# A change to a kernel

A Trainium2 kernel in raw Bass for eight cores. Each change is traced through the code before it is run; then its result is given, and at the end why.

## The inputs

From the reference program:

~~~python
D_MODEL = 1024
BATCH = 1
SEQ = 1024
DEPTH = 1
CONV_CH = D_MODEL
CONV_WIDTH = 31
HEAD_DIM = 128
HEADS_PER_GROUP = 4
ATTN_GROUPS = ((128, 1), (512, 4), (2048, 16))
N_GROUPS = len(ATTN_GROUPS)
N_ATTN_HEADS = HEADS_PER_GROUP * N_GROUPS
ATTN_WIDTH = N_ATTN_HEADS * HEAD_DIM
ATTN_OUT_WIDTH = HEADS_PER_GROUP * HEAD_DIM
BLOCK = 128
D_FF = 2816
EPS = 1e-6
IN_WIDTH = 2 * CONV_CH + 3 * ATTN_WIDTH + 2 * D_MODEL
kernel_name = "hybrid_conformer_dilated_attn_block"
_drawn_inputs = setup_inputs
def setup_inputs(seed: int = 0) -> dict:
    key = jax.random.key(seed)
    ks = jax.random.split(key, 24)
    def w(k, shape, fan_in):
        return jax.random.normal(k, shape, jnp.float32) * (fan_in ** -0.5)
    def gain(k, shape):
        return 1.0 + 0.02 * jax.random.normal(k, shape, jnp.float32)
    def small(k, shape):
        return 0.02 * jax.random.normal(k, shape, jnp.float32)
    Lr = DEPTH
    return {
        "x": jax.random.normal(ks[0], (BATCH, SEQ, D_MODEL), jnp.float32),
        "ffn1_norm": gain(ks[1], (Lr, D_MODEL)),
        "ffn1_w_gate": w(ks[2], (Lr, D_MODEL, D_FF), D_MODEL),
        "ffn1_w_up": w(ks[3], (Lr, D_MODEL, D_FF), D_MODEL),
        "ffn1_w_down": w(ks[4], (Lr, D_FF, D_MODEL), D_FF),
        "mix_norm": gain(ks[5], (Lr, D_MODEL)),
        "w_in": w(ks[6], (Lr, D_MODEL, IN_WIDTH), D_MODEL),
        "conv_dw_kernel": w(ks[7], (Lr, CONV_WIDTH, CONV_CH), CONV_WIDTH),
        "conv_dw_bias": small(ks[8], (Lr, CONV_CH)),
        "conv_ln_gain": gain(ks[9], (Lr, CONV_CH)),
        "conv_ln_bias": small(ks[10], (Lr, CONV_CH)),
        "conv_w_out": w(ks[11], (Lr, CONV_CH, D_MODEL), CONV_CH),
        "attn_w_out": w(ks[12], (Lr, ATTN_OUT_WIDTH, D_MODEL), ATTN_OUT_WIDTH),
        "w_o": w(ks[13], (Lr, D_MODEL, D_MODEL), D_MODEL),
        "ffn2_norm": gain(ks[14], (Lr, D_MODEL)),
        "ffn2_w_gate": w(ks[15], (Lr, D_MODEL, D_FF), D_MODEL),
        "ffn2_w_up": w(ks[16], (Lr, D_MODEL, D_FF), D_MODEL),
        "ffn2_w_down": w(ks[17], (Lr, D_FF, D_MODEL), D_FF),
        "final_norm": gain(ks[18], (D_MODEL,)),
    }
def setup_inputs(seed=0):
    import zlib
    import numpy as np
    out = dict(_drawn_inputs(seed))
    spreads = {}
    factors = {'ffn1_norm': 6.014,
     'mix_norm': 6.257,
     'conv_dw_bias': 34.26,
     'conv_ln_gain': 172.755,
     'conv_ln_bias': 177.68,
     'ffn2_norm': 28.902,
     'final_norm': 24.284}
    for name, (base, spread) in spreads.items():
        noise = np.random.default_rng([zlib.crc32(name.encode()), seed]).standard_normal(out[name].shape)
        drawn = base * np.exp(spread * noise) if base else spread * noise
        out[name] = __import__('jax').numpy.asarray(drawn.astype(out[name].dtype))
    for name, factor in factors.items():
        out[name] = (out[name] * factor).astype(out[name].dtype)
    return out
~~~

## The kernel

This version passes the check below. Parts that the changes do not touch are left out, as marked.

~~~python
from contextlib import ExitStack
import numpy as np
import concourse.bass as bass
from concourse import mybir
F32 = mybir.dt.float32
F32R = mybir.dt.float32r
ALU = mybir.AluOpType
ACT = mybir.ActivationFunctionType
AXX = mybir.AxisListType.X
CORES = 8
P = 128
SEQ = 1024
D_MODEL = 1024
KT = D_MODEL // P
D_FF = 2816
FT = D_FF // P
TAPS = 31
CONV_STEPS = KT * TAPS
SLOTS = 4
GROUPS = 3
DILATION = (1, 4, 16)
SCALE = float(P) ** -0.5
EPS = 1e-6
MASKED = 1e30
WINDOW = 2 * P
OWN = 3 * P
TOKENS = 704
PART = TOKENS // 2
NEAR = 320
NEAR_EACH = 192
CONV_FROM = 48
CONV_EACH = NEAR_EACH - CONV_FROM
SPAN = ((NEAR, TOKENS), (P, 4 * P), (0, 4 * P))
BLOCKS = tuple((hi - lo) // P for lo, hi in SPAN)
KEYS = sum(hi - lo for lo, hi in SPAN)
KEY_AT = (0, 384, 768, KEYS)
TOKEN_BLOCKS = (0, P, 2 * P, 3 * P, NEAR, NEAR + P, NEAR + 2 * P)
FIRST_BLOCK = (4, 1, 0)
OWN_BLOCK = 3
CHUNKS = (4, 2, 4, 4, 4, 4)
PLAIN = CHUNKS[0]
FIRST_TILE = tuple(sum(CHUNKS[:c]) for c in range(len(CHUNKS)))
GRANULE = 512
RING = 10
STAGE = 7
G_TILE, G_DOWN, LOADS = [], [], []
D_TILE, D_DOWN = [], []
_g = 0
for _c, _n in enumerate(CHUNKS):
    for _i in range(_n):
        G_TILE.append(_g)
        D_TILE.append(len(LOADS))
        _w = STAGE if _c else 4
        LOADS.append((_g, _w))
        _g += _w
    G_DOWN.append(_g)
    D_DOWN.append(len(LOADS))
    for _ in range(2):
        LOADS.append((_g, 4))
        _g += 4
G_END = _g
N_LOADS = len(LOADS)
LANDED = []
for _d, (_, _w) in enumerate(LOADS):
    _n = 32 if _w == STAGE else 16
    LANDED.append(_n + (LANDED[_d - 2] if _d >= 2 else 0))
F_OPS = []
for _d, (_g, _w) in enumerate(LOADS):
    _down = [_c for _c in range(len(CHUNKS)) if _d - D_DOWN[_c] in (0, 1)]
    _wide = CHUNKS[_down[0]] * P if _down else GRANULE
    _at = 0 if _w == STAGE else 3
    _first = 0
    while _first < _w:
        _n = min(2, _w - _first, RING - (_g + _first) % RING)
        if _first % 2:
            _n = 1
        F_OPS.append((_d, _at + _first, _g + _first, _n, _wide))
        _first += _n
FF2 = (512,) * 5 + (256,)
WO_ORDER = ((0, 0), (1, 0), (0, 1), (1, 1), (2, 0), (2, 1), (3, 0), (3, 1))
WO_LAST = tuple(WO_ORDER.index((j, 1)) for j in range(4))
_next = 0
def _take(n):
    global _next
    _next += n
    return _next - n
S_V, S_K = [()] * GROUPS, [0] * GROUPS
S_V[2] = (_take(1), _take(1), _take(1))
S_U = _take(2 * KT)
S_V[2] += (_take(1),)
S_Q = [_take(4) for _ in range(GROUPS)]
for _g in (2, 1, 0):
    S_K[_g] = _take(4)
for _g in (1, 0):
    S_V[_g] = tuple(_take(1) for _ in range(4))
S_GATES = _take(2 * KT)
S_ATTN = _take(SLOTS)
S_CONV = _take(KT)
S_WO = _take(KT)
S_UP2, S_DOWN2 = [], []
for _n in range(len(FF2) + 1):
    if _n < len(FF2):
        S_UP2.append(_take(KT if FF2[_n] == 512 else KT // 2))
    if _n >= 1:
        S_DOWN2.append(_take(FF2[_n - 1] // P))
N_SLABS = _next
N_DMAS = N_SLABS // 2
SLAB = 1024
N_RAW = 3
N_W = RING // 2
EXTRA_FROM = ((S_V[0][3] + N_W) // 2 + N_RAW, (S_CONV + N_W) // 2 + N_RAW + 2, (S_WO + N_W) // 2 + N_RAW + 3)
EXTRA_SLOTS = ((3, 4), (5,), (6, 7, 8))
SLOT, LAST_IN_SLOT, LOAD_NUMBER = [], [], []
_free = list(range(N_RAW))
for _d in range(N_DMAS):
    for _at, _slots in zip(EXTRA_FROM, EXTRA_SLOTS):
        if _d == _at:
            _free = list(_slots) + _free
    _slot = _free.pop(0)
    _free.append(_slot)
    _before = [_e for _e in range(_d) if SLOT[_e] == _slot]
    SLOT.append(_slot)
    LAST_IN_SLOT.append(_before[-1] if _before else None)
    LOAD_NUMBER.append(len(_before) + 1)
N_SLOTS = N_RAW + sum(len(_slots) for _slots in EXTRA_SLOTS)
X_BEFORE = (0, 4, 6, 7)
V_NORM1, V_MIX, V_NORM2, V_LNG, V_LNB, V_DWB = range(0, 48, 8)
V_TAPS = 48
N_VEC = V_TAPS + KT * TAPS
C_IDENT, C_MEAN = 0, P
N_CONST = 2 * P
N_SLOPES = SLOTS * GROUPS
BANK_USES, B_TILE, B_DOWN = [], [], []
for _c, _n in enumerate(CHUNKS):
    for _i in range(FIRST_TILE[_c], FIRST_TILE[_c] + _n):
        B_TILE.append(len(BANK_USES))
        if _i < PLAIN:
            BANK_USES += [("gate", _i)] * 2 + [("up", _i)] * 2
            if _i == 0:
                BANK_USES += [("mean", 0)] * 2
        else:
            BANK_USES += [(_what, _i - PLAIN) for _what in ("P6", "P1", "P7", "P5", "P4")]
    B_DOWN.append(len(BANK_USES))
    for _j in range(KT):
        BANK_USES += [("down", KT * _c + _j)] * 2
BANK_FROM = len(BANK_USES) % 8
N_DOWN1 = KT * len(CHUNKS)
FORM_T1, FORM_T3, FORM_T2, FORM_B21, FORM_T4, FORM_B11, FORM_B22 = range(7)
UNITS = [("q", 1), ("q", 2), ("q_t", 1), ("q", 3), ("q_t", 2), ("q_t", 3)] + [("k", _n + 1) for _n in range(SLOTS * GROUPS)]
Q_UNIT, Q_T_UNIT, K_UNIT = (0, 1, 3), (2, 4, 5), 6
def build_block(nc, x_in, w_slabs, vecs, consts, slopes_in, dists, final_gain, out):
    with ExitStack() as ctx:
        def alloc(name, shape, dt=F32, scope=ctx):
            return scope.enter_context(nc.sbuf_tensor(name, shape, dt))
        def sem(name):
            return ctx.enter_context(nc.semaphore(name))
        raw = alloc("raw", [P, 2 * STAGE, GRANULE])
        w_hi = alloc("w_hi", [P, RING, GRANULE], F32R)
        w_lo = alloc("w_lo", [P, RING, GRANULE], F32R)
        vec = alloc("vec", [P, N_VEC])
        const = alloc("const", [P, N_CONST])
        ident = const[:, C_IDENT:C_IDENT + P]
        mean_ones = const[:, C_MEAN:C_MEAN + P]
        slopes = alloc("slopes", [P, N_SLOPES])
        eps = alloc("eps", [P, 1])
        scores_odd = alloc("scores_odd", [P, KEYS])
        rstd = scores_odd[:, 0:TOKENS]
        tok_rstd = alloc("tok_rstd", [P, len(TOKEN_BLOCKS)])
        neg_max = alloc("neg_max", [P, SLOTS])
        denom = alloc("denom", [P, SLOTS])
        row_sq = alloc("row_sq", [P, 2, 2])
        row_rstd = alloc("row_rstd", [P, 2])
        with ExitStack() as model:
            h_hi = alloc("h_hi", [P, KT, TOKENS], F32R, model)
            h_lo = alloc("h_lo", [P, KT, TOKENS], F32R, model)
            t_hi = alloc("t_hi", [P, 3, 4, PART], F32R, model)
            t_lo = alloc("t_lo", [P, 3, 4, PART], F32R, model)
        with ExitStack() as attention:
            p_t = alloc("p_t", [P, KEYS], F32, attention)
            gates = alloc("gates", [P, 2, D_MODEL], F32, attention)
            a_hi = alloc("a_hi", [P, SLOTS, P], F32R, attention)
            a_lo = alloc("a_lo", [P, SLOTS, P], F32R, attention)
            n_hi = alloc("n_hi", [P, KT, P], F32R, attention)
            n_lo = alloc("n_lo", [P, KT, P], F32R, attention)
            late_raw = alloc("late_raw", [P, 2, 2 * SLAB], F32, attention)
            alloc("attention_rest", [P, 2 * KT * TOKENS - KEYS - 2 * D_MODEL - 2 * SLOTS * P - 2 * KT * P - 4 * SLAB], F32,
                  attention)
            v_tok = [alloc(f"v_tok{g}", [P, BLOCKS[g], SLOTS * P], F32, attention) for g in range(GROUPS)]
            x_own = alloc("x_own", [P, D_MODEL], F32, attention)
            dist = alloc("dist", [P, KEYS], F32, attention)
            y = alloc("y", [P, KT, P], F32, attention)
        with ExitStack() as second:
            last_raw = alloc("last_raw", [P, 3, 2 * SLAB], F32, second)
            alloc("attention_place", [P, 2 * KT * TOKENS - 6 * SLAB], F32, second)
            f2_hi = alloc("f2_hi", [P, FT, P], F32R, second)
            f2_lo = alloc("f2_lo", [P, FT, P], F32R, second)
            alloc("x_own_place", [P, sum(BLOCKS) * SLOTS * P + D_MODEL - 2 * FT * P], F32, second)
            later_raw = alloc("later_raw", [P, 2 * SLAB], F32, second)
        alloc("h_place", [P, 2 * KT * TOKENS + 24 * PART])
        with ExitStack() as ffn1:
            x_t = alloc("x_t", [P, KT, TOKENS], F32, ffn1)
            f_hi = alloc("f_hi", [P, max(CHUNKS), TOKENS], F32R, ffn1)
            f_lo = alloc("f_lo", [P, max(CHUNKS), TOKENS], F32R, ffn1)
            squares2 = alloc("squares2", [P, 2, TOKENS], F32, ffn1)
            gbuf, hid = squares2[:, 0], squares2[:, 1]
            acc = alloc("acc", [P, TOKENS], F32, ffn1)
            half_sum = acc[:, :].rearrange("p (h t) -> p h t", h=2)
        with ExitStack() as mixer:
            with ExitStack() as convolution:
                z = alloc("z", [P, KT, 2, CONV_EACH], F32, convolution)
            with ExitStack() as squares:
                y_square = alloc("y_square", [P, KT, P], F32, squares)
            alloc("z_place", [P, KT, 2, CONV_EACH], F32, mixer)
            with ExitStack() as gating:
                u_gate = alloc("u_gate", [P, 2, 2 * CONV_EACH], F32, gating)
                u_val = alloc("u_val", [P, 2, 2 * CONV_EACH], F32, gating)
            with ExitStack() as queries:
                q_tok = alloc("q_tok", [P, 2, SLOTS * P], F32, queries)
            scores_even = alloc("scores_even", [P, KEYS], F32, mixer)
            s_buf = (scores_even, scores_odd)
            ln_rstd = alloc("ln_rstd", [P, P], F32, mixer)
            k_t = [alloc(f"k_t{g}", [P, SLOTS, BLOCKS[g] * P], F32, mixer) for g in range(GROUPS)]
            q_t = [alloc(f"q_t{g}", [P, SLOTS, P], F32, mixer) for g in range(GROUPS)]
            own_hi = alloc("own_hi", [P, KT, P], F32R, mixer)
            own_lo = alloc("own_lo", [P, KT, P], F32R, mixer)
        with ExitStack() as last:
            mix_a = alloc("mix_a", [P, D_MODEL], F32, last)
            mix = alloc("mix", [P, D_MODEL], F32, last)
            m_hi = alloc("m_hi", [P, KT, P], F32R, last)
            m_lo = alloc("m_lo", [P, KT, P], F32R, last)
            x2 = alloc("x2", [P, D_MODEL], F32, last)
            h2_hi = alloc("h2_hi", [P, KT, P], F32R, last)
            h2_lo = alloc("h2_lo", [P, KT, P], F32R, last)
            g2 = alloc("g2", [P, 2, 512], F32, last)
            f2 = alloc("f2", [P, 2, 512], F32, last)
            gain_row = alloc("gain_row", [P, D_MODEL], F32, last)
            sq_row = alloc("sq_row", [P, 512], F32, last)
        ps = ctx.enter_context(nc.psum_tensor("ps", [P, 8, 512], F32))
        def pair(b):
            return ps[:, b % 8:b % 8 + 2, 0:PART]
        def part_bank(b):
            return ps[:, b % 8, 0:PART]
        def bank(n):
            return ps[:, (n + BANK_FROM) % 8, :]
        def parts(ap):
            return ap.rearrange("p (h t) -> p h t", h=2)
        def conv_columns(ap):
            return ap[:, NEAR:TOKENS].rearrange("p (s j) -> p s j", s=2)[:, :, CONV_FROM:NEAR_EACH]
        def two(ap):
            return ap.rearrange("p (s j) -> p s j", s=2)
        def quarter(b):
            return bank(b)[:, 0:2 * P]
        SET_A, SET_B = (7, 0, 1), (2, 3, 4)
        SCORE_BANKS = (SET_A, SET_A, SET_B, SET_A)
        WEIGHT_BANKS = (SET_A, SET_B, SET_A, SET_B)
        LN_BANK = 4
        U_BANK = ((4, 5), (6, 7))
        VALUE_BANKS = ((4, 5, 6), (6, 2, 3), (0, 1, 2, 3))
        GATE_BANKS, YA_BANKS = (5, 6), (0, 1)
        YC_BANK, TURN_BANK, WO_BANK = (5, 6, 7, 2), (3, 4, 3, 4), (0, 1, 5, 6)
        HIDDEN_BANKS, DOWN_BANKS = ((7, 2), (0, 1)), (5, 6)
        slab_loaded = [sem(f"slab_loaded{i}") for i in range(N_SLOTS)]
        first_landed = sem("first_landed")
        load_landed = [sem(f"load_landed{i}") for i in range(2)]
        granule_rounded, granule_split, granule_used = sem("granule_rounded"), sem("granule_split"), sem("granule_used")
        sums_made, product_ready = sem("sums_made"), sem("product_ready")
        p1_kept, u2_made, u3_made, c22_made, t5_made, c21_made, first_gate, w_made = (
            sem("p1_kept"), sem("u2_made"), sem("u3_made"), sem("c22_made"), sem("t5_made"), sem("c21_made"), sem("first_gate"),
            sem("w_made"))
        first_act, second_act = sem("first_act"), sem("second_act")
        normed, t1_made, t3_made, t2_made, t4_made = (
            sem("normed"), sem("t1_made"), sem("t3_made"), sem("t2_made"), sem("t4_made"))
        form_rounded, form_ready = sem("form_rounded"), sem("form_ready")
        slab_rounded, slab_split, slab_used = sem("slab_rounded"), sem("slab_split"), sem("slab_used")
        vec_loaded, const_loaded, slopes_loaded = sem("vec_loaded"), sem("const_loaded"), sem("slopes_loaded")
        dist_loaded, gain_loaded = sem("dist_loaded"), sem("gain_loaded")
        eps_made, table_loaded = sem("eps_made"), sem("table_loaded")
        x_loaded = [sem(f"x_loaded{d}") for d in range(KT)]
        prep_rounded, prep_ready = sem("prep_rounded"), sem("prep_ready")
        squared, square_added = sem("squared"), sem("square_added")
        mean_ready, rooted, rstd_ready = sem("mean_ready"), sem("rooted"), sem("rstd_ready")
        gate_ready, gate_scaled, gate_act, gate_weighted = (
            sem("gate_ready"), sem("gate_scaled"), sem("gate_act"), sem("gate_weighted"))
        up_ready, hid_made, f_rounded, f_ready = sem("up_ready"), sem("hid_made"), sem("f_rounded"), sem("f_ready")
        down_ready, down_added = sem("down_ready"), sem("down_added")
        x_turned, x_own_made = sem("x_turned"), sem("x_own_made")
        u_ready, u_scaled, u_gated, z_made = sem("u_ready"), sem("u_scaled"), sem("u_gated"), sem("z_made")
        conv_step = sem("conv_step")
        v_ready, v_made, k_ready, k_made = sem("v_ready"), sem("v_made"), sem("k_ready"), sem("k_made")
        own_made = sem("own_made")
        q_ready, q_made, q_turned, q_t_made = sem("q_ready"), sem("q_made"), sem("q_turned"), sem("q_t_made")
        y_mean_ready, y_centred, y_squared = sem("y_mean_ready"), sem("y_centred"), sem("y_squared")
        y_var_ready, y_rooted, y_inverted, y_scaled = (
            sem("y_var_ready"), sem("y_rooted"), sem("y_inverted"), sem("y_scaled"))
        y_biased, y_act, n_rounded, n_ready = sem("y_biased"), sem("y_act"), sem("n_rounded"), sem("n_ready")
        gates_ready, gates_kept, gates_act = sem("gates_ready"), sem("gates_kept"), sem("gates_act")
        scores_ready, biased, max_made, max_negated = (
            sem("scores_ready"), sem("biased"), sem("max_made"), sem("max_negated"))
        exp_made, denom_inverted, p_ready = sem("exp_made"), sem("denom_inverted"), sem("p_ready")
        p_turned, p_t_made = sem("p_turned"), sem("p_t_made")
        o_ready, a_rounded, a_ready = sem("o_ready"), sem("a_rounded"), sem("a_ready")
        yc_ready, yc_gated, ya_ready, ya_gated, mixed = (
            sem("yc_ready"), sem("yc_gated"), sem("ya_ready"), sem("ya_gated"), sem("mixed"))
        m_turned, m_rounded, m_ready = sem("m_turned"), sem("m_rounded"), sem("m_ready")
        wo_ready, x2_made, x2_turned, h2_rounded, h2_ready = (
            sem("wo_ready"), sem("x2_made"), sem("x2_turned"), sem("h2_rounded"), sem("h2_ready"))
        row_squared, row_summed, row_rooted, row_inverted = (
            sem("row_squared"), sem("row_summed"), sem("row_rooted"), sem("row_inverted"))
# ... lines 309 to 315 left out
        def flat(ap):
            return ap.rearrange("p a b -> p (a b)")
# ... lines 318 to 326 left out
        def raw_slab(s):
            return raw_slot(s // 2)[:, s % 2 * SLAB:(s % 2 + 1) * SLAB]
        def ring_slab(w, s):
            at = (G_END + 2 * s) % RING
            return flat(w[:, at:at + 2, :])
        def staged(d, first, n, wide=GRANULE):
            at = STAGE * (d % 2) + first
            return raw[:, at:at + n, 0:wide]
        def ringed(w, g, n, wide=GRANULE):
            return w[:, g % RING:g % RING + n, 0:wide]
        def spare(d):
            return flat(staged(d, 0, 3))[:, 0:4 * PART].rearrange("p (k t) -> p k t", k=4)
        first_part, second_part = slice(0, PART), slice(PART, TOKENS)
        def form(n, hi, t):
            if n in (FORM_T1, FORM_T2, FORM_T3):
                at = {FORM_T1: 0, FORM_T2: 1, FORM_T3: 2}[n]
                return t[:, at]
            k, part = {FORM_B11: (0, first_part), FORM_T4: (0, second_part), FORM_B21: (4, first_part),
                       FORM_B22: (4, second_part)}[n]
            return hi[:, k:k + 4, part]
        def form_hi(n):
            return form(n, h_hi, t_hi)
        def form_lo(n):
            return form(n, h_lo, t_lo)
        row_temp = squares2[:, :, :].rearrange("p a (h t) -> p (a h) t", h=2)
        def form_temp(n):
            if n == FORM_B11:
                return row_temp
            return spare({FORM_T1: 0, FORM_T3: 1, FORM_T2: 0, FORM_B21: 1, FORM_T4: 0, FORM_B22: 1}[n])
# ... lines 356 to 362 left out
                sp.dma_start(x_t[:, d], x_in[d]).then_inc(x_loaded[d], 16)
            for d in range(1, N_LOADS):
                if d < len(X_BEFORE):
                    sp.wait_ge(x_loaded[X_BEFORE[d]], 16)
                if d == 2:
                    sp.dma_start(const[:, :], consts).then_inc(const_loaded, 16)
                if d >= 2:
                    sp.wait_ge(granule_split, sum(LOADS[d - 2]))
                if LOADS[d][1] == STAGE:
                    if d == D_TILE[PLAIN]:
                        sp.wait_ge(form_ready, FORM_T4 + 1)
                    elif d == D_TILE[PLAIN] + 1:
                        sp.wait_ge(form_ready, FORM_B22 + 1)
                    sp.dma_start(flat(staged(d, 1, 1)), w_slabs[d][:, 0:GRANULE]).then_inc(load_landed[d % 2], 16)
                    sp.dma_start(flat(staged(d, 4, 3)), w_slabs[d][:, GRANULE:4 * GRANULE]).then_inc(load_landed[d % 2], 16)
                else:
                    sp.dma_start(flat(staged(d, 3, 4)), w_slabs[d]).then_inc(load_landed[d % 2], 16)
                if d == 4:
                    sp.dma_start(slopes[:, :], slopes_in).then_inc(slopes_loaded, 16)
            for d in range(N_DMAS):
                if d < N_RAW:
                    sp.wait_ge(granule_split, sum(LOADS[min(N_LOADS - 2 + d, N_LOADS - 1)]))
                else:
                    if d == EXTRA_FROM[0]:
                        sp.wait_ge(v_ready, sum(BLOCKS))
                    if d == EXTRA_FROM[1]:
                        sp.wait_ge(n_ready, 1)
                    if d == EXTRA_FROM[2]:
                        sp.wait_ge(yc_gated, 4)
                        sp.wait_ge(ya_gated, 2)
                    if LAST_IN_SLOT[d] is not None:
                        sp.wait_ge(slab_split, 2 * LAST_IN_SLOT[d] + 2)
                sp.dma_start(raw_slot(d), w_slabs[N_LOADS + d]).then_inc(slab_loaded[SLOT[d]], 16)
                if d == 2 * N_RAW:
                    sp.wait_ge(product_ready, 7 * (FT - PLAIN))
                    sp.dma_start(dist[:, :], dists).then_inc(dist_loaded, 16)
            for h in range(2):
                sp.wait_ge(final_made[h], 1)
                sp.dma_start(out[:, h * 512:(h + 1) * 512], mix[:, h * 512:(h + 1) * 512]).then_inc(out_stored, 16)
            sp.wait_ge(out_stored, 32)
        @block.gpsimd
        def _(pool):
            p = nc.gpsimd
            def add_squares(n):
                for i in range(KT):
                    pool.wait_ge(squared, KT * n + i + 1)
                    if i == 0:
                        if n:
                            pool.wait_ge(mean_ready, 1)
                            pool.wait_ge(w_made, FT - PLAIN)
                        p.tensor_copy(acc[:, :], squares2[:, i % 2]).then_inc(square_added, 1)
                    else:
                        pool.wait_ge(square_added, KT * n + i)
                        p.tensor_tensor(acc[:, :], acc[:, :], squares2[:, i % 2], ALU.add).then_inc(square_added, 1)
            add_squares(0)
            add_squares(1)
            pool.wait_ge(prep_ready, 2 * KT)
            pool.wait_ge(rstd_ready, 3)
            own = slice(OWN, OWN + P)
            p.tensor_copy(own_hi[:, :, :], h_hi[:, :, own].bitcast(F32)).then_inc(own_made, 1)
            p.tensor_copy(own_lo[:, :, :], h_lo[:, :, own].bitcast(F32)).then_inc(own_made, 1)
            for i in range(KT):
                pool.wait_ge(u_gated, i + 1)
                pool.wait_ge(u_scaled, 2 * i + 2)
                p.tensor_tensor(z[:, i].rearrange("p s j -> p (s j)"), u_val[:, i % 2], u_gate[:, i % 2],
                                ALU.mult).then_inc(z_made, 1)
            pool.wait_ge(y_scaled, 1)
            for i in range(KT):
                p.tensor_scalar(y[:, i, :], y[:, i, :], vec[:, V_LNG + i:V_LNG + i + 1], vec[:, V_LNB + i:V_LNB + i + 1],
                                ALU.mult, ALU.add).then_inc(y_biased, 1)
            pool.wait_ge(o_ready, SLOTS)
            pool.wait_ge(gates_ready, 4)
            pool.dma_start(gain_row[:, :], final_gain.to_broadcast([P, D_MODEL])).then_inc(gain_loaded, 16)
            for j in range(4):
                at = slice(j * 256, (j + 1) * 256)
                pool.wait_ge(ya_gated, j // 2 + 1)
                pool.wait_ge(yc_gated, j + 1)
                p.tensor_tensor(mix[:, at], mix[:, at], mix_a[:, at], ALU.add).then_inc(mixed, 1)
        @block.tensor
        def _(pe):
            def products(dst, left, right, start, stop):
                first = pe.matmul(dst, left[0], right[0], start=start, stop=False)
                pe.matmul(dst, left[0], right[1], start=False, stop=False)
                return first, pe.matmul(dst, left[1], right[0], start=False, stop=stop)
            def weights(s, cols):
                return ring_slab(w_hi, s)[:, cols], ring_slab(w_lo, s)[:, cols]
            def cols(k, width=P):
                return slice(k * width, (k + 1) * width)
            def opened(s, first, before=1):
                first.then_inc(slab_used if s else granule_used, before)
            def wait_bank(b):
                if b >= 8:
                    what, n = BANK_USES[b - 8]
                    freed = {"gate": gate_scaled, "up": hid_made, "down": down_added, "mean": rooted, "P6": u2_made,
                             "P1": first_gate, "P7": u3_made, "P5": w_made, "P4": c21_made}[what]
                    pe.wait_ge(freed, n + 1)
            def both_parts(b, g, k, moving, start, stop):
                hi, lo = w_hi[:, g % RING, cols(k)], w_lo[:, g % RING, cols(k)]
                m_hi, m_lo = moving
                dst = [pair(b)[:, h] for h in range(2)]
                part = [cols(h, PART) for h in range(2)]
                first = None
                for h in range(2):
                    at = pe.matmul(dst[h], hi, m_hi[:, part[h]], start=start, stop=False)
                    first = first or at
                    pe.matmul(dst[h], hi, m_lo[:, part[h]], start=False, stop=False)
                for h in range(2):
                    end = pe.matmul(dst[h], lo, m_hi[:, part[h]], start=False, stop=stop)
                return first, end
            def statistics(n, dst):
                pe.wait_ge(const_loaded, 16)
                pe.wait_ge(square_added, KT * (n + 1))
                for h in range(2):
                    end = pe.matmul(dst(h), mean_ones, acc[:, cols(h, PART)], start=True, stop=True)
                return end
            for k0 in range(0, KT, 4):
                for w, done in enumerate((gate_ready, up_ready)):
                    g = 2 * w + k0 // 4
                    pe.wait_ge(granule_split, 2 * w + 2)
                    for k in range(k0, k0 + 4):
                        pe.wait_ge(prep_ready, k + 1)
                        _, end = both_parts(B_TILE[0] + 2 * w, g, k % 4, (h_hi[:, k], h_lo[:, k]), k == 0, k == KT - 1)
                    if k0 + 4 == KT:
                        end.then_inc(done, 1)
            statistics(0, lambda h: pair(B_TILE[0] + 4)[:, h]).then_inc(mean_ready, 1)
            def plain_tile(i):
                for w, done in enumerate((gate_ready, up_ready)):
                    b = B_TILE[i] + 2 * w
                    wait_bank(b)
                    for k in range(KT):
                        g = G_TILE[i] + 2 * w + k // 4
                        pe.wait_ge(granule_split, g + 1)
                        first, end = both_parts(b, g, k % 4, (h_hi[:, k], h_lo[:, k]), k == 0, k == KT - 1)
                        if k % 4 == 0:
                            first.then_inc(granule_used, 4 if g == 4 else 1)
                    end.then_inc(done, 1)
            def product(dst, g, n, start, stop):
                pe.wait_ge(granule_split, g + 1)
                pe.wait_ge(form_ready, n + 1)
                m_hi, m_lo = form_hi(n), form_lo(n)
                for k in range(4):
                    hi, lo = w_hi[:, g % RING, cols(k)], w_lo[:, g % RING, cols(k)]
                    at = pe.matmul(dst, hi, m_hi[:, k], start=start and k == 0, stop=False)
                    if k == 0:
                        at.then_inc(granule_used, 1)
                    pe.matmul(dst, hi, m_lo[:, k], start=False, stop=False)
                    end = pe.matmul(dst, lo, m_hi[:, k], start=False, stop=stop and k == 3)
                end.then_inc(product_ready, 1)
            def seven_products(i):
                g, b, n = G_TILE[i], B_TILE[i], i - PLAIN
                wait_bank(b)
                product(part_bank(b), g, FORM_T2, True, True)
                wait_bank(b + 1)
                product(part_bank(b + 1), g + 1, FORM_B11, True, True)
                wait_bank(b + 2)
                product(part_bank(b + 2), g + 2, FORM_T3, True, True)
                wait_bank(b + 3)
                product(part_bank(b + 3), g + 3, FORM_T1, True, True)
                wait_bank(b + 4)
                product(part_bank(b + 4), g + 4, FORM_T4, True, True)
                pe.wait_ge(p1_kept, n + 1)
                product(part_bank(b + 1), g + 5, FORM_B21, True, True)
                pe.wait_ge(t5_made, n + 1)
                product(part_bank(b + 3), g + 6, FORM_B22, True, True)
            def early(n):
                return 3 if n == 2 else 2
            def down_part(c, j, first_f, end_f):
                n, b, g = CHUNKS[c], B_DOWN[c] + 2 * j, G_DOWN[c] + j
                if first_f == 0:
                    wait_bank(b)
                    pe.wait_ge(granule_split, g + 1)
                for f in range(first_f, end_f):
                    pe.wait_ge(f_ready, FIRST_TILE[c] + f + 1)
                    first, end = both_parts(b, g, f, (f_hi[:, f], f_lo[:, f]), f == 0, f == n - 1)
                    if f == (n - 1 if 1 <= j < early(n) else 0):
                        first.then_inc(granule_used, 1)
                if end_f == n:
                    end.then_inc(down_ready, 1)
            for c, n in enumerate(CHUNKS):
                for i in range(max(1, FIRST_TILE[c]), FIRST_TILE[c] + n):
                    if i < PLAIN:
                        plain_tile(i)
                    else:
                        seven_products(i)
                for j in range(early(n)):
                    down_part(c, j, 0, n - 1)
                for j in range(early(n)):
                    down_part(c, j, n - 1, n)
                for j in range(early(n), KT):
                    down_part(c, j, 0, n)
            def value_slab(g, j, banks):
                s = S_V[g][j]
                pe.wait_ge(slab_split, s + 1)
                for kk in range(2):
                    k = 2 * j + kk
                    if g == 2:
                        pe.wait_ge(prep_ready, KT + k + 1)
                    for b in range(BLOCKS[g]):
                        t = slice(SPAN[g][0] + b * P, SPAN[g][0] + (b + 1) * P)
                        first, end = products(bank(banks[b]), (h_hi[:, k, t], h_lo[:, k, t]),
                                              weights(s, cols(kk, 512)), k == 0, k == KT - 1)
                        if kk == 0 and b == 0:
                            opened(s, first)
                        if k == KT - 1:
                            end.then_inc(v_ready, 1)
            pe.wait_ge(down_added, N_DOWN1 - 2)
            value_slab(2, 0, (0, 1, 2, 3))
            value_slab(2, 1, (0, 1, 2, 3))
            pe.wait_ge(down_added, N_DOWN1)
            statistics(1, lambda h: bank(4 + h)[:, 0:PART])
            for b, t in enumerate(TOKEN_BLOCKS):
                end = pe.matmul(bank(4)[:, PART + b:PART + b + 1], acc[:, t:t + P], mean_ones[:, 0:1],
                                start=True, stop=True)
            end.then_inc(mean_ready, 1)
            for d in range(KT):
                end = pe.transpose(bank(6 + d // 4)[:, cols(d % 4)], x_t[:, d, OWN:OWN + P], ident)
            end.then_inc(x_turned, 1)
            value_slab(2, 2, (0, 1, 2, 3))
            for i in range(KT):
                for w in range(2):
                    s, b = S_U + 2 * i + w, U_BANK[i % 2][w]
                    if i == 0:
                        pe.wait_ge(prep_ready, 2 * KT)
                        pe.wait_ge(rooted, 4)
                    elif i == 1:
                        pe.wait_ge(x_own_made, 2)
                    else:
                        pe.wait_ge(u_scaled, 2 * (i - 2) + w + 1)
                    pe.wait_ge(slab_split, s + 1)
                    for k in range(KT):
                        first, end = products(two(bank(b)[:, 0:2 * CONV_EACH]), weights(s, cols(k)),
                                              (conv_columns(h_hi[:, k]), conv_columns(h_lo[:, k])), k == 0, k == KT - 1)
                        if k == 0:
                            opened(s, first)
                    end.then_inc(u_ready, 1)
            value_slab(2, 3, (0, 1, 2, 3))
            def wait_read(what, count):
                pe.wait_ge({"q": q_made, "q_t": q_t_made, "k": k_made}[what], count)
            def wait_unit(n):
                if n < 4:
                    pe.wait_ge(u_scaled, 2 * (KT - 2) + n + 1)
                elif n < 8:
                    pe.wait_ge(v_made, n - 4 + 1)
                else:
                    wait_read(*UNITS[n - 8])
            def queries(g):
                wait_unit(Q_UNIT[g])
                for j in range(4):
                    s = S_Q[g] + j
                    pe.wait_ge(slab_split, s + 1)
                    for kk in range(2):
                        k = 2 * j + kk
                        first, end = products(bank(4 + Q_UNIT[g]), (own_hi[:, k], own_lo[:, k]),
                                              weights(s, cols(kk, 512)), k == 0, k == KT - 1)
                        if kk == 0:
                            opened(s, first)
                end.then_inc(q_ready, 1)
            def turn_queries(g):
                pe.wait_ge(q_made, g + 1)
                wait_unit(Q_T_UNIT[g])
                for m in range(SLOTS):
                    end = pe.transpose(bank(4 + Q_T_UNIT[g])[:, cols(m)], q_tok[:, g % 2, cols(m)], ident)
                end.then_inc(q_turned, 1)
            def key_head(g, m):
                (lo, hi), s, n = SPAN[g], S_K[g] + m, K_UNIT + (2 - g) * SLOTS + m
                wait_unit(n)
                pe.wait_ge(slab_split, s + 1)
                for k in range(KT):
                    first, end = products(bank(4 + n)[:, 0:hi - lo], weights(s, cols(k)),
                                          (h_hi[:, k, lo:hi], h_lo[:, k, lo:hi]), k == 0, k == KT - 1)
                    if k == 0:
                        opened(s, first)
                end.then_inc(k_ready, 1)
            pe.wait_ge(own_made, 2)
            queries(0)
            queries(1)
            turn_queries(0)
            queries(2)
            turn_queries(1)
            for g in (2, 1, 0):
                for m in range(SLOTS):
                    key_head(g, m)
                    if g == 2 and m == 0:
                        turn_queries(2)
            def channel_mean(done):
                src = y if done is y_mean_ready else y_square
                for i in range(KT):
                    end = pe.matmul(bank(LN_BANK)[:, 0:P], mean_ones, src[:, i, :], start=(i == 0), stop=(i == KT - 1))
                end.then_inc(done, 1)
            def scores(m):
                if m == 0:
                    pe.wait_ge(k_made, SLOTS * GROUPS)
                    pe.wait_ge(q_t_made, GROUPS)
                elif m == 1:
                    pe.wait_ge(biased, GROUPS)
                elif m == 2:
                    pe.wait_ge(v_made, sum(BLOCKS))
                else:
                    pe.wait_ge(p_t_made, 3)
                    pe.wait_ge(a_ready, 1)
                for g in range(GROUPS):
                    end = pe.matmul(bank(SCORE_BANKS[m][g])[:, 0:BLOCKS[g] * P], q_t[g][:, m, :], k_t[g][:, m, :],
                                    start=True, stop=True)
                    end.then_inc(scores_ready, 1)
            def turn_weights(m):
                pe.wait_ge(p_ready, m + 1)
                pe.wait_ge(biased, GROUPS * (2, 3, 4, 4)[m])
                if m == 3:
                    pe.wait_ge(y_rooted, 1)
                if m >= 2:
                    pe.wait_ge(a_ready, m - 1)
                for n in range(KEYS // P):
                    end = pe.transpose(bank(WEIGHT_BANKS[m][n // 4])[:, cols(n % 4)], s_buf[m % 2][:, cols(n)], ident)
                    if n % 4 == 3 or n == KEYS // P - 1:
                        end.then_inc(p_turned, 1)
            def attend(m):
                pe.wait_ge(v_made, sum(BLOCKS))
                pe.wait_ge(p_t_made, 3 * (m + 1))
                n = 0
                for g in range(GROUPS):
                    for b in range(BLOCKS[g]):
                        end = pe.matmul(bank(WEIGHT_BANKS[m][0])[:, 0:P], v_tok[g][:, b, cols(m)], p_t[:, cols(n)],
                                        start=(n == 0), stop=(n == KEYS // P - 1))
                        n += 1
                end.then_inc(o_ready, 1)
            def rows_slab(s, left, banks, start, stop, done):
                pe.wait_ge(slab_split, s + 1)
                for h in range(2):
                    first, end = products(bank(banks[h]), left, weights(s, cols(h, 512)), start, stop)
                    if h == 0:
                        opened(s, first)
                    if stop:
                        end.then_inc(done, 1)
            def gate_slabs(w, first, end):
                if first == 0:
                    if w:
                        pe.wait_ge(gates_kept, 2)
                    else:
                        pe.wait_ge(v_made, sum(BLOCKS))
                for k in range(first, end):
                    rows_slab(S_GATES + w * KT + k, (own_hi[:, k], own_lo[:, k]), GATE_BANKS, k == 0, k == KT - 1, gates_ready)
# ... lines 704 to 739 left out
            def turn_mixed(j):
                pe.wait_ge(mixed, j + 1)
                if j >= 2:
                    pe.wait_ge(m_ready, j - 1)
                for i in range(2):
                    end = pe.transpose(quarter(TURN_BANK[j])[:, cols(i)], mix[:, cols(2 * j + i)], ident)
                end.then_inc(m_turned, 1)
# ... lines 747 to 761 left out
            def turn_residual(j):
                pe.wait_ge(x2_made, j + 1)
                if j >= 2:
                    pe.wait_ge(h2_ready, 2 * (j - 1))
                for i in range(2):
                    end = pe.transpose(quarter(TURN_BANK[j])[:, cols(i)], x2[:, cols(2 * j + i)], ident)
                end.then_inc(x2_turned, 1)
# ... lines 769 to 820 left out
            def down_chunk(n):
                pe.wait_ge(f2_ready, n + 1)
                for i in range(FF2[n] // P):
                    f = 4 * n + i
                    if n + 2 == len(FF2) and i == 2:
                        turn_hidden(n + 1)
                    rows_slab(S_DOWN2[n] + i, (f2_hi[:, f], f2_lo[:, f]), DOWN_BANKS, f == 0, f == FT - 1, down2_ready)
# ... lines 828 to 847 left out
        def _(act):
# ... lines 849 to 882 left out
            def at_slab(s):
                split_until(s + N_W)
            def square(n, i):
                if i >= 2:
                    act.wait_ge(square_added, KT * n + i - 1)
                a.activation(squares2[:, i % 2], x_t[:, i], ACT.Square).then_inc(squared, 1)
# ... lines 889 to 900 left out
            def round_form(n):
                a.activation(form_hi(n), form_temp(n), ACT.Copy).then_inc(form_rounded, 1)
            def round_hidden1(i):
                act.wait_ge(hid_made, i + 1)
                a.activation(f_hi[:, i - FIRST_TILE[chunk_of(i)]], hid, ACT.Copy).then_inc(f_rounded, 1)
            def chunk_of(i):
                return max(c for c in range(len(CHUNKS)) if FIRST_TILE[c] <= i)
            def second_gate(i):
                act.wait_ge(w_made, i - PLAIN + 1)
                a.activation(gbuf[:, second_part], gbuf[:, second_part], ACT.Silu).then_inc(second_act, 1)
# ... lines 911 to 931 left out
            round_form(FORM_B22)
            for c, n in enumerate(CHUNKS):
                for i in range(max(PLAIN, FIRST_TILE[c]), FIRST_TILE[c] + n):
                    if i > FIRST_TILE[c]:
# ... lines 936 to 951 left out
                for j in range(KT):
                    split_to(G_DOWN[c] + j + RING)
                    if c == len(CHUNKS) - 1:
                        act.wait_ge(down_added, KT * c + j + 1)
                        square(1, j)
# ... lines 957 to 967 left out
            def keep_values(g, n0):
                for b in range(BLOCKS[g]):
                    t = FIRST_BLOCK[g] + b
                    act.wait_ge(v_ready, n0 + b + 1)
                    a.activation(v_tok[g][:, b, :], bank(VALUE_BANKS[g][b]), ACT.Copy,
                                 scale=tok_rstd[:, t:t + 1]).then_inc(v_made, 1)
# ... lines 974 to 990 left out
            def keep_turned_queries(g):
                act.wait_ge(q_turned, g + 1)
                a.activation(q_t[g][:, :, :], bank(4 + Q_T_UNIT[g]).rearrange("p (m t) -> p m t", m=SLOTS),
                             ACT.Copy).then_inc(q_t_made, 1)
# ... lines 995 to 1004 left out
            def exponentials(m):
                act.wait_ge(max_negated, m + 1)
                a.activation(s_buf[m % 2][:, :], s_buf[m % 2][:, :], ACT.Exp, bias=neg_max[:, m:m + 1], scale=SCALE,
                             accum_out=denom[:, m:m + 1]).then_inc(exp_made, 1)
            def normalise(m):
                act.wait_ge(denom_inverted, m + 1)
                a.activation(s_buf[m % 2][:, :], s_buf[m % 2][:, :], ACT.Copy,
                             scale=denom[:, m:m + 1]).then_inc(p_ready, 1)
            def keep_turned_weights(m):
                for n in range(3):
                    width = min(512, KEYS - 512 * n)
                    act.wait_ge(p_turned, 3 * m + n + 1)
                    a.activation(p_t[:, 512 * n:512 * n + width], bank(WEIGHT_BANKS[m][n])[:, 0:width],
                                 ACT.Copy).then_inc(p_t_made, 1)
            def round_output(m):
                act.wait_ge(o_ready, m + 1)
                a.activation(a_hi[:, m, :], bank(WEIGHT_BANKS[m][0])[:, 0:P], ACT.Copy).then_inc(a_rounded, 1)
# ... lines 1022 to 1096 left out
            def gate_hidden(n):
                act.wait_ge(gate2_ready, n + 1)
                if n >= 2:
                    act.wait_ge(f2_made, n - 1)
                a.activation(g2[:, n % 2, 0:FF2[n]], bank(HIDDEN_BANKS[n % 2][0])[:, 0:FF2[n]], ACT.Silu,
                             scale=row_rstd[:, 0:1]).then_inc(gate2_act, 1)
            def round_hidden(n):
                tiles = FF2[n] // P
                act.wait_ge(f2_turned, n + 1)
                a.activation(f2_hi[:, 4 * n:4 * n + tiles, :],
                             bank(TURN_BANK[n % 2])[:, 0:FF2[n]].rearrange("p (i t) -> p i t", i=tiles),
                             ACT.Copy).then_inc(f2_rounded, 1)
# ... lines 1109 to 1126 left out
        def _(dve):
# ... lines 1128 to 1130 left out
            def split_to(g):
                while ops_done[0] < len(F_OPS) and F_OPS[ops_done[0]][2] < g:
                    d, at, first, n, wide = F_OPS[ops_done[0]]
                    dve.wait_ge(granule_rounded, first + n)
                    v.tensor_tensor(ringed(w_lo, first, n, wide), staged(d, at, n, wide),
                                    ringed(w_hi, first, n, wide).bitcast(F32), ALU.subtract).then_inc(granule_split, n)
                    ops_done[0] += 1
            def split_until(n):
                split_to(G_END)
                for s in range(done[0], min(n, N_SLABS)):
                    dve.wait_ge(slab_rounded, s + 1)
                    v.tensor_tensor(ring_slab(w_lo, s), raw_slab(s), ring_slab(w_hi, s).bitcast(F32),
                                    ALU.subtract).then_inc(slab_split, 1)
                    done[0] = s + 1
            def at_slab(s):
                split_until(s + N_W)
# ... lines 1147 to 1164 left out
            def normalise(dst, k0, n, part):
                for k in range(n):
                    v.scalar_tensor_tensor(dst[:, k], x_t[:, k0 + k, part], vec[:, V_NORM1 + k0 + k:V_NORM1 + k0 + k + 1],
                                           rstd[:, part], ALU.mult, ALU.mult).then_inc(normed, 1)
            def rest_of_form(n):
                dve.wait_ge(form_rounded, n + 1)
                v.tensor_tensor(form_lo(n), form_temp(n), form_hi(n).bitcast(F32), ALU.subtract).then_inc(form_ready, 1)
# ... lines 1172 to 1217 left out
            def first_sums(i):
                d = D_TILE[i]
                dve.wait_ge(load_landed[d % 2], LANDED[d])
                at = STAGE * (d % 2)
                v.tensor_tensor(staged(d, 2, 2), raw[:, at + 1:at + 5:3, :],
                                staged(d, 6, 1).broadcast_to([P, 2, GRANULE]), ALU.add).then_inc(sums_made, 1)
            def second_sum(i):
                d = D_TILE[i]
                dve.wait_ge(sums_made, 3 * (i - PLAIN) + 1)
                v.tensor_tensor(staged(d, 0, 1), staged(d, 3, 1), staged(d, 1, 1), ALU.add).then_inc(sums_made, 1)
            def third_sum(i):
                d = D_TILE[i]
                dve.wait_ge(sums_made, 3 * (i - PLAIN) + 2)
                v.tensor_tensor(staged(d, 6, 1), staged(d, 0, 1), staged(d, 5, 1), ALU.add).then_inc(sums_made, 1)
            def second_gate(i):
                n, b = i - PLAIN, B_TILE[i]
                dve.wait_ge(product_ready, 7 * n + 7)
                dve.wait_ge(t5_made, n + 1)
                v.tensor_tensor(gbuf[:, second_part], part_bank(b + 3), gbuf[:, second_part], ALU.add).then_inc(w_made, 1)
            def make_hidden(i):
                n = i - PLAIN
                dve.wait_ge(c21_made, n + 1)
                dve.wait_ge(first_act, n + 1)
                dve.wait_ge(second_act, n + 1)
                v.tensor_tensor(hid, hid, gbuf, ALU.mult).then_inc(hid_made, 1)
            def rest_of_hidden1(i, f):
                dve.wait_ge(f_rounded, i + 1)
                v.tensor_tensor(f_lo[:, f], hid, f_hi[:, f].bitcast(F32), ALU.subtract).then_inc(f_ready, 1)
            for c, n in enumerate(CHUNKS):
                for i in range(max(PLAIN, FIRST_TILE[c]), FIRST_TILE[c] + n):
                    g, b, u = G_TILE[i], B_TILE[i], i - PLAIN
# ... lines 1249 to 1279 left out
                last = FIRST_TILE[c] + n - 1
                following = CHUNKS[c + 1] if c + 1 < len(CHUNKS) else 0
                if c:
                    second_gate(last)
# ... lines 1284 to 1354 left out
            def keep_keys(g, m):
                (lo, hi), n = SPAN[g], (2 - g) * SLOTS + m
                dve.wait_ge(k_ready, n + 1)
                v.tensor_tensor(k_t[g][:, m, :], bank(4 + K_UNIT + n)[:, 0:hi - lo], rstd[:, lo:hi],
                                ALU.mult).then_inc(k_made, 1)
# ... lines 1360 to 1365 left out
            def over_tiles(ap):
                return ap.unsqueeze(1).broadcast_to([P, KT, P])
# ... lines 1368 to 1381 left out
            def invert_sum(m):
                dve.wait_ge(exp_made, m + 1)
                v.reciprocal(denom[:, m:m + 1], denom[:, m:m + 1]).then_inc(denom_inverted, 1)
            def rest_of_output(m):
                dve.wait_ge(a_rounded, m + 1)
                v.tensor_tensor(a_lo[:, m, :], bank(WEIGHT_BANKS[m][0])[:, 0:P], a_hi[:, m, :].bitcast(F32),
                                ALU.subtract).then_inc(a_ready, 1)
# ... lines 1389 to 1437 left out
            def rest_of_mixed(j):
                dve.wait_ge(m_rounded, j + 1)
                v.tensor_tensor(m_lo[:, 2 * j:2 * j + 2, :], quarter(TURN_BANK[j]).rearrange("p (i t) -> p i t", i=2),
                                m_hi[:, 2 * j:2 * j + 2, :].bitcast(F32), ALU.subtract).then_inc(m_ready, 1)
# ... lines 1442 to 1451 left out
            def rest_of_h2(j):
                dve.wait_ge(h2_rounded, 2 * j + 2)
                for k in (2 * j, 2 * j + 1):
                    v.scalar_tensor_tensor(h2_lo[:, k, :], quarter(TURN_BANK[j])[:, k % 2 * P:k % 2 * P + P],
                                           vec[:, V_NORM2 + k:V_NORM2 + k + 1], h2_hi[:, k, :].bitcast(F32),
                                           ALU.mult, ALU.subtract).then_inc(h2_ready, 1)
# ... lines 1458 to 1466 left out
            def row_factor(n):
                dve.wait_ge(row_squared, 2 * n + 2)
                v.tensor_tensor(row_sq[:, n, 0:1], row_sq[:, n, 0:1], row_sq[:, n, 1:2], ALU.add).then_inc(row_summed, 1)
                dve.wait_ge(row_rooted, n + 1)
                v.reciprocal(row_rstd[:, n:n + 1], row_rstd[:, n:n + 1]).then_inc(row_inverted, 1)
# ... lines 1472 to 1481 left out
            def rest_of_hidden(n):
                tiles = FF2[n] // P
                dve.wait_ge(f2_rounded, n + 1)
                v.tensor_tensor(f2_lo[:, 4 * n:4 * n + tiles, :],
                                bank(TURN_BANK[n % 2])[:, 0:FF2[n]].rearrange("p (i t) -> p i t", i=tiles),
                                f2_hi[:, 4 * n:4 * n + tiles, :].bitcast(F32), ALU.subtract).then_inc(f2_ready, 1)
# ... lines 1488 to 1522 left out
def _column_tokens(core):
    end = WINDOW * (core // 2 + 1) + core % 2
    own = end - 2 * np.arange(4 * P, 0, -1)
    return np.concatenate([own, own[NEAR:] - 1])
def _distances(core):
# ... lines 1528 to 1530 left out
    for g, (lo, hi) in enumerate(SPAN):
# ... lines 1532 to 1534 left out
        valid = (key >= 0) & (back >= 0) & (back % DILATION[g] == 0) & (steps <= P)
        cols.append(np.where(valid, steps, MASKED))
    return np.concatenate(cols, axis=1).astype(np.float32)
def _columns(w, first):
    return w[:, first:first + P].reshape(KT, P, P).transpose(1, 0, 2).reshape(P, SLAB)
def _loads(t):
    gate, up, down = (t[n][0] for n in ("ffn1_w_gate", "ffn1_w_up", "ffn1_w_down"))
    for c, n in enumerate(CHUNKS):
        first = FIRST_TILE[c]
        for i in range(first, first + n):
# ... lines 1545 to 1558 left out
    def pairs_of_rows(first):
        rows = w_in[:, first:first + 512].reshape(4, 2, P, 512)
        for j in range(4):
            yield rows[j].transpose(1, 0, 2).reshape(P, SLAB)
    def heads(g):
        for m in range(SLOTS):
            yield _columns(w_in, q0 + width + (g * SLOTS + m) * P)
    def values(g):
        yield from pairs_of_rows(q0 + 2 * width + g * SLOTS * P)
# ... lines 1568 to 1604 left out
def kernel(**inputs):
# ... lines 1606 to 1625 left out
    for core in range(CORES):
        x_cols = np.zeros((D_MODEL, TOKENS), np.float32)
        for col, token in enumerate(_column_tokens(core)):
            if token >= 0:
                x_cols[:, col] = t["x"][0, token]
        in_maps.append({"x_in": x_cols.reshape(KT, P, TOKENS), "dists": _distances(core), **shared})
    nc = _bacc.Bacc("TRN2", target_bir_lowering=False, num_devices=CORES)
    names = ("x_in", "w_slabs", "vecs", "consts", "slopes_in", "dists", "final_gain")
    args = [nc.dram_tensor(n, in_maps[0][n].shape, F32, kind="ExternalInput").ap() for n in names]
    out = nc.dram_tensor("out_rows", (P, D_MODEL), F32, kind="ExternalOutput").ap()
# ... lines 1636 to 1638 left out
    for core in range(CORES):
# ... lines 1640 to 1643 left out
~~~

## The check

Each version is built for the chip and then run in the instruction-level simulator with its race detector on. The run must end, and the outputs must be finite and agree with the reference within bounds. A version can fail by a data race, a semaphore race, a deadlock, NaN or inf, wrong values, a read of memory that it has not written, or a refusal by the build. The simulator fills memory that was never written with NaN and refuses most reads of bytes that still belong to an earlier tile.

## Change 1, to the kernel above

~~~diff
--- before.py
+++ after.py
@@ -37,7 +37,7 @@
 TOKEN_BLOCKS = (0, P, 2 * P, 3 * P, NEAR, NEAR + P, NEAR + 2 * P)
 FIRST_BLOCK = (4, 1, 0)
 OWN_BLOCK = 3
-CHUNKS = (4, 2, 4, 4, 4, 4)
+CHUNKS = (4, 4, 4, 4, 3, 3)
 PLAIN = CHUNKS[0]
 FIRST_TILE = tuple(sum(CHUNKS[:c]) for c in range(len(CHUNKS)))
 GRANULE = 512
@@ -140,6 +140,8 @@
                 BANK_USES += [("mean", 0)] * 2
         else:
             BANK_USES += [(_what, _i - PLAIN) for _what in ("P6", "P1", "P7", "P5", "P4")]
+    if len(BANK_USES) % 2:
+        BANK_USES.append(BANK_USES[-8])
     B_DOWN.append(len(BANK_USES))
     for _j in range(KT):
         BANK_USES += [("down", KT * _c + _j)] * 2
@@ -525,7 +527,7 @@
                 pe.wait_ge(t5_made, n + 1)
                 product(part_bank(b + 3), g + 6, FORM_B22, True, True)
             def early(n):
-                return 3 if n == 2 else 2
+                return 3 if n == 3 else 2
             def down_part(c, j, first_f, end_f):
                 n, b, g = CHUNKS[c], B_DOWN[c] + 2 * j, G_DOWN[c] + j
                 if first_f == 0:
~~~

### Trace

1. Hunks.
 - `CHUNKS` goes from (4,2,4,4,4,4) to (4,4,4,4,3,3). This moves `FIRST_TILE`, `G_TILE`, `G_DOWN`, `LOADS`, `F_OPS`, `BANK_USES` and `BANK_FROM`.
 - One `BANK_USES` entry is appended when the list length is odd before `B_DOWN`, which concerns PSUM bank numbers.
 - `early(n)` returns 3 for n == 3 instead of n == 2. This changes the down columns started before the last hidden tile, and the point of `granule_used`.

2. Sizes. The sum is still 22 = `FT`, and `FIRST_TILE` = (0,4,8,12,16,19). `max(CHUNKS)` stays 4, so `f_hi` and `f_lo` keep their shape. There are still six chunks, so `N_LOADS` and `G_END` do not change. A chunk of 3 gives `_wide` = 384, within a 512 granule. `_loads` is partly left out, so its padding to that width is not visible.

3. Is the padding sound? Chunk 0 takes 18 uses, then 16 downs, reaching 34. Chunks 1 to 3 take 20+16 each: 70, 106, 142. Chunk 4 starts at 142 and takes 15, reaching 157, which is odd. The append copies entry 149. Banks 157 and 149 are both bank 5, so a later `wait_bank(165)` names that bank's real previous user. `B_DOWN[4]` = 158, and `pair(158)` is banks 6 and 7, so no slice runs past bank 7. Chunk 5 starts at 174, reaches 189, is padded to 190 and ends at 206.

4. `BANK_FROM` goes from 204 % 8 = 4 to 206 % 8 = 6. The last down column uses 204 and 205, banks 4 and 5. These are `bank(6)` and `bank(7)`. Value slabs take `bank(0..3)` after `down_added >= N_DOWN1 - 2`, which leaves only the last two columns, `bank(4..7)`. The printed later phases keep the same relative banks, so this is consistent.

5. Can `early(3) = 3` starve the weight ring? Columns j = 1, 2 release their granule at f = 2, and j = 0 at f = 0. Granule `G_DOWN`+2 reuses the slot of `G_DOWN`-8, the last granule of the middle tile, already consumed by PE. No cycle shows in the printed lines.

6. Does `wait_bank(b)` protect both banks of a pair? It reads only `BANK_USES[b - 8]`, while `both_parts` writes banks b and b+1. Let s be the chunk start for n = 4. Column j = 0 is at s+20 and replaces s+12, s+13: P7 and P5 of tile 2. Column j = 1 replaces P4 of tile 2 and P6 of tile 3. Only these two are early. Later columns follow `f_ready` of the last tile, whose `make_hidden` comes after all its frees. For P6 of tile 3, `t5_made` of that tile was awaited earlier; its link to `u2_made` is in left-out lines.

7. Now n = 3, chunk 4, s = 142. Tiles sit at 142, 147, 152, the pad at 157, downs from 158.
 - j = 0: 158, 159 replace 150 (P5) and 151 (P4) of the middle tile. `wait_bank(158)` names `w_made`. P4 is freed by `c21_made`, needed by that tile's `make_hidden`; the last tile's `t5_made` probably follows, since `gbuf` is single.
 - j = 1: 160, 161 replace 152 (P6) and 153 (P1) of the last tile. The wait is `u2_made` only. Bank 153 was rewritten by the `FORM_B21` product and is freed by `first_gate`, which is not awaited here.
 - j = 2: 162, 163 replace 154 (P7) and 155 (P5) of the last tile. The wait is `u3_made` only. Bank 155 was rewritten by the `FORM_B22` product and is freed by `w_made`.

8. Can anything else order j = 2 behind `w_made` of the last tile? `second_gate` reads `part_bank(b + 3)`, bank 155 % 8 = 3, after `product_ready, 7 * n + 7`. PE issues that product, then `down_part(c, j, 0, 2)` for j = 0, 1, 2. Its `f_ready` waits reach `FIRST_TILE[c] + 2`, so the first two tiles only. The last tile's `f_ready` is awaited only in the next loop. The remaining wait is `granule_split >= G_DOWN + 3`. Its place in DVE order is left out; the slot was freed by the middle tile, so the split can come before `second_gate(last)`.

9. So PE may write bank 163 % 8 = 3 with `start=True` while VectorE has yet to read, or is reading, the `FORM_B22` product there. The Trainium skill on PSUM states that a TensorE write and a VectorE access to the same bank and quadrant together are an error, with no arbitration. In the former two-tile chunk, the third early column replaced P1 and P7 of the last tile and waited on `first_gate`; the shift by two positions removed that cover. Chunk 5 repeats the pattern.

10. Weighing. Sizes, pad and later banks hold. The fault expected is the unordered second bank of the early pairs in chunks 4 and 5: `first_gate` at j = 1, and more clearly `w_made` at j = 2. The left-out DVE split order is the one thing that could still close it. The forecast is a PSUM data race.

Verdict before the run: it fails with a data race (chance of passing: 22 in 100).

### Result

The version failed with a data race.

~~~text
PsumBankConflict: PSUM bank conflict (core 0): PE WRITE(ps) and the earlier DVE READ(ps) both use PSUM bank 1, partitions 0-31, and nothing orders them: the earlier instruction is DVE instruction #363 and engine PE is only synchronized with DVE instructions through #361.
Prior Instruction I-8348 : DVE TensorTensor wait:S[product_ready]>=104 out=[dt.float32@squares2_set:[[1408, 128], [1, 352]]] in=[dt.float32@ps_set+512:[[4096, 128], [1, 352]], dt.float32@squares2_set:[[1408, 128], [1, 352]]] op=AluOpType.add  update:S[first_gate]++1
Current Instruction I-3427 :  PE Matmult out=[dt.float32@ps_set+512:[[4096, 128], [1, 352]]] in=[dt.float32r@f_hi_set+352:[[2816, 128], [1, 352]], dt.float32r@w_hi_set+2048:[[5120, 128], [1, 128]]] start_tensor_calc=True stop_tensor_calc=False tile_size=(128, 128) tile_position=(0, 0) 
~~~

## Trying a fix

Step 7, `j = 1` of chunk 4, is this fault: bank 1 is use 161 over 153, and `product_ready` 104 = 7·14+6 marks tile 18's `first_gate`, not awaited. `down_part` must wait for both banks; this also covers `j = 2` and chunk 5.

~~~diff
--- before.py
+++ after.py
@@ -533,4 +533,5 @@
                 if first_f == 0:
                     wait_bank(b)
+                    wait_bank(b + 1)
                     pe.wait_ge(granule_split, g + 1)
                 for f in range(first_f, end_f):
~~~

The second wait names `first_gate` for bank 161 and `w_made` for bank 163. The early columns 1 and 2 release granules only after the last tile's `f_ready`, so waiting longer there adds no cycle. Column 0 now waits for `c21_made` of the middle tile before its release, which is likely harmless. What remains is the left-out split order and loads for chunks of 3, which may hide a second fault. Chance of passing: 84 in 100.

The patched version passed the check.

The run confirms that the second wait orders bank 1 and that chunks of 3 and the pad pass; the patched version was not run on a chip. The patch cures the fault. It gives up the overlap of column 2's first products with the last tile's `second_gate`; that wait was not tested alone. The forecast's "bank 161" and "bank 163" are uses, in banks 1 and 3. "likely harmless" rested on left-out lines.

## Why change 1 failed

The deciding rule is from the Trainium skill's page on PSUM: TensorE and VectorE on one bank and quadrant at once raise an error, with no arbitration. A chip could also lose the unread sum (not run).

Before the change, the third early column of the n = 2 chunk replaced P1 and P7 of the last tile. P1 was in the first bank of its pair, so the single `wait_bank(b)` waited on `first_gate`.

The trace in hindsight. The verdict was right. Step 7 decided it: at j = 1 "The wait is `u2_made` only", with bank 153 freed by `first_gate`.

Step 9 is false in "the shift by two positions". With L the last tile's first use, the pairs of columns 1 and 2 were L−1, L and L+1, L+2. They are now L, L+1 and L+2, L+3, a shift of one.

The result settles that no left-out DVE split orders j = 1. Step 10 put j = 2 "more clearly"; the message names j = 1, earlier in PE order. The j = 2 pair (P5, `w_made`) is likely a second fault, not run alone; the patched version waits for it.

Step 3 speaks of "a later `wait_bank(165)`", but the failing version never makes that call: its down columns call `wait_bank` only at even numbers, so the copied entry is not read there. The patched version does make it, at j = 3.

Steps 6, 7 (j = 0) and 8 lean on left-out lines.

To carry over. When chunk sizes move a two-bank accumulator against single-bank uses, list the previous user of each of its two banks for every early column, and check that a wait covers the last reader of both.
